# A change to a kernel

A Trainium2 kernel in Tile. Each change is traced through the code before it is run; then its result is given, and at the end why.

## The inputs

From the reference program:

~~~python
D_MODEL = 1024
BATCH = 1
SEQ = 1024
DEPTH = 1
CHUNK = 64
GMLP_BLOCK = 128
GMLP_GROUPS = 4
GMLP_GROUP_WIDTH = 128
GMLP_WIDTH = GMLP_GROUPS * GMLP_GROUP_WIDTH
MLA_HEADS = 8
QK_NOPE_DIM = 64
QK_ROPE_DIM = 32
QK_HEAD_DIM = QK_NOPE_DIM + QK_ROPE_DIM
V_HEAD_DIM = 64
Q_LORA_RANK = 256
KV_LORA_RANK = 128
MLA_WIDTH = MLA_HEADS * V_HEAD_DIM
MIX_WIDTH = GMLP_WIDTH + MLA_WIDTH
ROPE_THETA = 10000.0
Q_BLOCK = 128
IN_PROJ_OFFSETS = (512, 1024, 1280, 1408)
IN_PROJ_WIDTH = 1440
FFN_HIDDEN = 2816
RMS_EPS = 1e-6
kernel_name = "hybrid_gmlp_mla_macaron_block"
_first_inputs = setup_inputs
_narrow_inputs = setup_inputs
~~~

The reference program's inputs, by name, type and shape:

~~~text
x: float32 [1, 1024, 1024]
positions: int32 [1, 1024]
ffn1_norm: float32 [1, 1024]
ffn1_w_gate: float32 [1, 1024, 2816]
ffn1_w_up: float32 [1, 1024, 2816]
ffn1_w_down: float32 [1, 2816, 1024]
mix_norm: float32 [1, 1024]
w_in: float32 [1, 1024, 1440]
gmlp_v_norm: float32 [1, 4, 128]
gmlp_w_s: float32 [1, 4, 128, 128]
gmlp_b_s: float32 [1, 4, 128]
q_latent_norm: float32 [1, 256]
w_uq: float32 [1, 256, 768]
kv_latent_norm: float32 [1, 128]
w_ukv: float32 [1, 128, 1024]
q_head_norm: float32 [1, 96]
k_head_norm: float32 [1, 96]
gmlp_out_norm: float32 [1, 512]
mla_out_norm: float32 [1, 512]
w_out: float32 [1, 1024, 1024]
ffn2_norm: float32 [1, 1024]
ffn2_w_gate: float32 [1, 1024, 2816]
ffn2_w_up: float32 [1, 1024, 2816]
ffn2_w_down: float32 [1, 2816, 1024]
final_norm: float32 [1, 1024]
~~~

## The kernel

This version passes the check below. Parts that the changes do not touch are left out, as marked.

~~~python
# ... lines 1 to 4 stand in the diff
import concourse.tile as tile
from concourse import mybir
from concourse.masks import make_identity
F32 = mybir.dt.float32
F32R = mybir.dt.float32r
BF16 = mybir.dt.bfloat16
I32 = mybir.dt.int32
AF = mybir.ActivationFunctionType
# ... lines 13 to 16 left out
P = 128
D = 1024
KD = D // P
S = 1024
NT = S // P
FH = 2816
NF = FH // P
GW = 512
H = 8
DN, DR, DV = 64, 32, 64
DQ = DN + DR
QL, KL = 256, 128
LAT = QL + KL + DR
LATS = ((0, QL), (QL, QL + KL), (QL + KL, LAT))
EPS = 1e-6
QSCALE = float(np.float32(DQ) ** np.float32(-0.5))
# ... lines 33 to 36 left out
def pieces(value, bits, count):
    out = []
    for _ in range(count):
# ... lines 40 to 49 left out
        out.append(float(p))
        value -= p
    return out
def f(ap):
    return ap.bitcast(F32)
class View:
    __slots__ = ("buf",)
    def __init__(self, buf):
        self.buf = buf
    def __getitem__(self, index):
# ... lines 60 to 62 left out
    rearrange = bitcast = unsqueeze = to_broadcast = _same
class Recorder:
    def __init__(self, dry, step):
        self.dry, self.step = dry, step
    def __getattr__(self, name):
        def issue(*args, **kwargs):
            d = self.dry
# ... lines 70 to 76 stand in the diff
        self.clock, self.bufs = 0.0, {"sb": [], "ps": []}
        self.vector = self.scalar = self.gpsimd = self.sync = Recorder(self, 0.01)
        self.tensor = Recorder(self, 1.0)
    def take(self, space, shape, name, dt=F32):
        b = [int(np.prod(shape[1:])), self.clock, self.clock, name]
        self.bufs[space].append(b)
        return View(b)
    def const(self, shape, name, dt=F32):
        return View(None)
# ... lines 86 to 105 stand in the diff
    done = np.zeros(len(size), bool)
    for i in order:
        near = np.flatnonzero(done & (first <= last[i] + reach[i]) & (last >= first[i] - reach[i]))
        room = np.full(blocks, reach[i])
        for j in near:
            gap = max(first[i] - last[j], first[j] - last[i])
            s = room[at[j]:at[j] + size[j]]
            np.minimum(s, gap if gap > 0 else -1.0, out=s)
        w = np.lib.stride_tricks.sliding_window_view(room, size[i]).min(axis=1)
        best = w.max()
        if best <= 0:
            return at, i
        at[i] = np.flatnonzero(w == best)[0]
        done[i] = True
    return at, None
class Real:
# ... lines 122 to 128 stand in the diff
        self.drams = ctx.enter_context(tc.tile_pool(name="dram", bufs=1, space=DRAM))
        self.consts = ctx.enter_context(tc.tile_pool(name="cp", bufs=1))
        self.smalls = ctx.enter_context(tc.tile_pool(name="sp", bufs=6))
        pool = ctx.enter_context(tc.tile_pool(name="sb", bufs=1))
        self.floats, self.ring, self.end, self.gaps = floats, pool.ring(4 * floats), 0, 0
        self.banks = psum.tile([P, 8 * 512], F32, name="psum")
    def skip(self, floats):
        if floats > 0:
            self.gaps += 1
            self.ring.tile([P, floats], F32, name=f"gap{self.gaps}")
    def take(self, space, shape, name, dt=F32):
        i = self.made[space]
        self.made[space] += 1
        size = int(np.prod(shape[1:]))
        assert self.sizes[space][i] == size
        if space == "ps":
            o = self.at[space][i] * 512
            return self.banks[:, o:o + size * 512]
        o = self.at[space][i] * GRAIN
        if o < self.end:
            self.skip(self.floats - self.end)
            self.end = 0
        self.skip(o - self.end)
        self.end = o + -(-size // 8) * 8
        return self.ring.tile(shape, dt, name=name)
    def const(self, shape, name, dt=F32):
        return self.consts.tile(shape, dt, name=name)
    def small(self, shape, name):
        return self.smalls.tile(shape, F32, tag=f"s{shape[1]}", name=name)
    def dram(self, shape, name):
# ... lines 159 to 164 stand in the diff
        dry = Dry()
        block(dry, *args)
        block(Real(ctx, tc, dry, FLOATS), *args)
def block(nc, x, positions, ffn1_norm, ffn1_w_gate, ffn1_w_up,
          ffn1_w_down, mix_norm, w_in, gmlp_v_norm, gmlp_w_s, gmlp_b_s, q_latent_norm, w_uq,
          kv_latent_norm, w_ukv, q_head_norm, k_head_norm, gmlp_out_norm, mla_out_norm, w_out,
          ffn2_norm, ffn2_w_gate, ffn2_w_up, ffn2_w_down, final_norm, out):
    mm = nc.tensor.matmul
    x = x[0]
    out = out[0]
    def tile_(shape, name, dt=F32):
        return nc.take("sb", shape, name, dt)
    def big(name):
        return nc.take("ps", [P, 2], name)
    def bank(name):
        return nc.take("ps", [P, 1], name)
    def small(name, w=1):
        return nc.small([P, w], name)
    ident = nc.const([P, P], "ident")
    nc.identity(ident)
    fold = nc.const([P, 64], "fold")
# ... lines 186 to 196 stand in the diff
        r = small(f"r_{name}", w)
        nc.gpsimd.tensor_tensor(r, ms, mhalf[:, 0:w], op=ALU.pow)
        return r
    def rsqrt_table(ms, name, w, r=None):
        r = small(f"r_{name}", w) if r is None else r
        t = small(f"t_{name}", w)
        nc.scalar.activation(r, ms, AF.Sqrt)
# ... lines 204 to 206 left out
        nc.vector.scalar_tensor_tensor(r, t, 1.5, r, op0=ALU.add, op1=ALU.mult)
        return r
    def row_rstd(src, junk, name, count):
        ss = small(f"ss_{name}")
        nc.scalar.activation(junk, src, AF.Square, accum_out=ss)
        return rsqrt_mean(ss, name, 1, count)
    def split(src, hi, lo):
        nc.scalar.copy(hi, src)
        nc.vector.tensor_tensor(lo, src, f(hi), op=ALU.subtract)
    def split_scaled(src, scale, hi, lo):
        nc.scalar.activation(hi, src, AF.Copy, scale=scale)
        nc.vector.scalar_tensor_tensor(lo, src, scale, f(hi), op0=ALU.mult, op1=ALU.subtract)
    def transposed(src, name):
        halves = [bank(f"tp{i}_{name}") for i in range(2)]
        for k in range(KD):
            nc.tensor.transpose(halves[k // 4][:, (k % 4) * P:(k % 4 + 1) * P], src[:, k * P:(k + 1) * P], ident)
# ... lines 223 to 226 left out
    def rows(t):
        return slice(t * P, (t + 1) * P)
    def load(dst, src):
        nc.sync.dma_start(dst, src)
        return dst
    def q_split(src, shape, name):
        hi, lo = tile_(shape, f"{name}_h", F32R), tile_(shape, f"{name}_l", F32R)
        split(src, hi, lo)
        return hi, lo
    steps = []
    class Step:
# ... lines 238 to 241 left out
        def before(self, lead, fn, floor=0):
            self.pre.append((max(self.index - lead, floor), fn))
            return self
        def do(self, fn):
            self.works.append(fn)
            return self
    def run_steps():
        agenda = {}
        for st in steps:
            for i, fn in st.pre:
                agenda.setdefault(i, []).append(fn)
        for st in steps:
            for fn in agenda.get(st.index, ()):
                fn()
            for fn in st.works:
                fn()
    NU = NF // 2
    HALVES = ((0, 2), (2, 4))
    class XOps:
        def __init__(self, name):
            self.nm, self.b, self.ops = name, {}, {}
        def tile(self, i, xt, g):
            xn = tile_([P, D], f"xn{i}_{self.nm}")
            normed(xt, g, xn, f"{self.nm}{i}")
            hv = transposed(xn, f"{self.nm}{i}")
            n, c = i // 4, (i % 4) * P
            for k in range(2):
                if i % 4 == 0:
                    self.b[k, n] = tile_([P, 4, 512], f"b{k}{n}_{self.nm}")
                nc.scalar.copy(self.b[k, n][:, :, c:c + P], hv[k])
# ... lines 272 to 277 stand in the diff
            hi, lo = self.ops[key]
# ... lines 279 to 299 stand in the diff
    FIRST = ("P1", "P2", "P5")
    QUARTERS = {"A11": (0, 0), "A21": (0, 1), "A12": (1, 0), "A22": (1, 1)}
    ORDER_H = ("A11", "A12", "S4", "A22", "S1", "S2", "S3")
    LEAD_LOAD, LEAD_SUM, LEAD_SPLIT = 9, 3, 2
    class GateUp:
        def __init__(self, tag, xo, wg, wu, hd):
            self.tag, self.xo, self.hd = tag, xo, hd
            self.wv = [w.rearrange("(k p) f -> p k f", p=P) for w in (wg, wu)]
            self.raw, self.s, self.ops, self.pairs, self.ev, self.h = {}, {}, {}, {}, {}, {}
        def load(self, u, k):
            r = tile_([P, 8, 256], f"raw{k}_{self.tag}{u}")
            for m in range(2):
                load(r[:, 4 * m:4 * m + 4, :], self.wv[m][:, 4 * k:4 * k + 4, u * 256:(u + 1) * 256])
            self.raw[u, k] = r
        def value(self, u, key):
            if key[0] == "S":
                return self.s[u, key]
            k, j = QUARTERS[key]
            return self.raw[u, k][:, :, j * P:(j + 1) * P]
        def sum(self, u, d, x0, x1, op):
            t = self.s[u, d] = tile_([P, 8, P], f"{d}_{self.tag}{u}")
            nc.vector.tensor_tensor(t, self.value(u, x0), self.value(u, x1), op=op)
        def sums(self, u, which):
            if which == 0:
                self.sum(u, "S1", "A21", "A22", ALU.add)
                self.sum(u, "S2", "S1", "A11", ALU.subtract)
            else:
                self.sum(u, "S4", "A12", "S2", ALU.subtract)
                self.sum(u, "S3", "A11", "A21", ALU.subtract)
        def split(self, u, key):
            v = self.value(u, key)
            hi = tile_([P, 8, P], f"{key}h_{self.tag}{u}", F32R)
            lo = tile_([P, 8, P], f"{key}l_{self.tag}{u}", F32R)
            nc.scalar.copy(hi, v)
            nc.vector.tensor_tensor(lo, v, f(hi), op=ALU.subtract)
            self.ops[u, key] = hi, lo
        def product(self, u, pn, ka, kb, pair):
            nm = f"{self.tag}{u}"
# ... lines 338 to 341 left out
            for m in range(2):
                o = bk[:, m * 512:(m + 1) * 512]
                n = 0
                for k in range(4):
                    for lhs, rhs in ((wh, xh), (wh, xl), (wl, xh)):
                        mm(o, lhs[:, 4 * m + k, :], rhs[:, k, :], start=pn in FIRST and n == 0, stop=n == 11,
# ... lines 348 to 350 left out
            if pn in ("P1", "P6", "P5"):
                ev[u, pn] = tile_([P, D], f"{pn}_{nm}")
                nc.scalar.copy(ev[u, pn], bk)
                return
            hk = {"P2": "A11", "P7": "A22", "P3": "A21", "P4": "A12"}[pn]
            h[u, hk] = tile_([P, 512], f"h{hk}_{nm}")
            if pn == "P4":
                sg = tile_([P, 512], f"sg_{nm}")
                nc.scalar.activation(sg, bk[:, 0:512], AF.Silu)
                nc.vector.tensor_tensor(h[u, hk], bk[:, 512:D], sg, op=ALU.mult)
            else:
                c = ev[u, {"P2": "P1", "P7": "P5", "P3": "P6"}[pn]]
                nc.vector.tensor_tensor(c, bk, c, op=ALU.add)
                nc.scalar.activation(c[:, 0:512], c[:, 0:512], AF.Silu)
                nc.vector.tensor_tensor(h[u, hk], c[:, 0:512], c[:, 512:D], op=ALU.mult)
            if pn == "P3":
                self.hsum(u, "S1", "A21", "A22", ALU.add)
                self.hsum(u, "S2", "S1", "A11", ALU.subtract)
                self.hsum(u, "S3", "A11", "A21", ALU.subtract)
            if pn == "P4":
                self.hsum(u, "S4", "A12", "S2", ALU.subtract)
            for key in {"P2": ("A11",), "P7": ("A22",), "P3": ("S1", "S2", "S3"), "P4": ("A12", "S4")}[pn]:
                r = (ORDER_H.index(key) * NU + u) * P
                nc.sync.dma_start(self.hd[r:r + P, :], h[u, key])
# ... lines 375 to 388 stand in the diff
                st.before(LEAD_SPLIT, lambda u=u, ka=ka: self.split(u, ka), floor)
            return at
    EARLY = [(0, BY_NAME["P1"]), (0, BY_NAME["P2"]), (1, BY_NAME["P1"]), (1, BY_NAME["P2"])]
    GU_ORDER = EARLY + [(u, p) for u in range(NU) for p in PRODUCTS if (u, p) not in EARLY]
    DOWN = (("P3", "S4", "B22", "B"), ("P1", "A11", "B11", "A"), ("P2", "A12", "B21", "B"), ("P6", "S2", "T2", "A"),
            ("P5", "S1", "T1", "B"), ("P7", "S3", "T3", "A"), ("P4", "A22", "T4", "A"))
    DOWN_FIRST = ("P3", "P1", "P2", "P5")
    CHUNKS = ((0, 2), (2, 2), (4, 2), (6, 2), (8, 2), (10, 1))
    BLOCKS = {"B11": (0, 0), "B12": (0, 1), "B21": (1, 0), "B22": (1, 1)}
# ... lines 398 to 401 left out
    class Down:
# ... lines 403 to 406 left out
        def load_w(self, key, ci):
            (k, n), (u0, nu) = BLOCKS[key], CHUNKS[ci]
            t = self.b[key, ci] = tile_([P, nu, 512], f"w{key}_{self.tag}{ci}")
            load(t, self.wdv[:, u0:u0 + nu, k, n * 512:(n + 1) * 512])
        def load_h(self, key, ci):
            u0, nu = CHUNKS[ci]
            r = (ORDER_H.index(key) * NU + u0) * P
            t = self.a[key, ci] = tile_([P, nu, 512], f"a{key}_{self.tag}{ci}")
            load(t, self.hd[r:r + nu * P, :].rearrange("(u p) t -> p u t", p=P))
# ... lines 416 to 419 left out
        def sums_early(self, ci):
            b, nu = self.b, CHUNKS[ci][1]
            t3 = b["T3", ci] = tile_([P, nu, 512], f"T3_{self.tag}{ci}")
            nc.vector.tensor_tensor(t3, b["B22", ci], b["B12", ci], op=ALU.subtract)
            t1 = b["T1", ci] = b["B12", ci]
            nc.vector.tensor_tensor(t1, t1, b["B11", ci], op=ALU.subtract)
        def sums_late(self, ci):
            b, nu = self.b, CHUNKS[ci][1]
            t2 = b["T2", ci] = tile_([P, nu, 512], f"T2_{self.tag}{ci}")
            nc.vector.tensor_tensor(t2, b["B22", ci], b["T1", ci], op=ALU.subtract)
            t4 = b["T4", ci] = b["B21", ci]
            nc.vector.tensor_tensor(t4, t4, t2, op=ALU.subtract)
        def split_l(self, key, ci):
            v = self.a.pop((key, ci))
            hi = tile_([P, CHUNKS[ci][1], 512], f"a{key}h_{self.tag}{ci}", F32R)
            lo = tile_([P, CHUNKS[ci][1], 512], f"a{key}l_{self.tag}{ci}", F32R)
# ... lines 436 to 438 left out
        def split_r(self, key, ci):
            v = self.b[key, ci]
            shape = [P, CHUNKS[ci][1], 512]
            hi = tile_(shape, f"w{key}h_{self.tag}{ci}", F32R)
            lo = tile_(shape, f"w{key}l_{self.tag}{ci}", F32R)
# ... lines 444 to 446 left out
        def product(self, pn, ka, kb, group, ci):
# ... lines 448 to 450 left out
            last = pn == "P4"
# ... lines 452 to 457 left out
            for c, j, t in work:
                (hh, hl), (dh, dl) = self.l[ka, c], self.r[kb, c]
                tl = rows(t)
# ... lines 461 to 478 left out
        def steps(self):
            made = {}
            for pn, ka, kb, group in DOWN:
                for ci in range(6):
                    st = made[pn, ci] = Step(lambda a=(pn, ka, kb, group, ci): self.product(*a))
                    st.before(LEAD_H, lambda ka=ka, ci=ci: self.load_h(ka, ci))
                    if pn in ("P3", "P1", "P2"):
                        st.before(LEAD_WD, lambda kb=kb, ci=ci: self.load_w(kb, ci))
                    if pn == "P2":
                        st.before(4, lambda ci=ci: self.load_w("B12", ci))
                        st.do(lambda ci=ci: self.sums_early(ci))
                    if pn == "P6":
                        st.before(2, lambda ci=ci: self.sums_late(ci))
                    st.before(LEAD_DS, lambda ka=ka, kb=kb, ci=ci: (self.split_l(ka, ci), self.split_r(kb, ci)))
            made["P3", 2].do(lambda: self.load_x(0))
            made["P6", 0].do(lambda: self.load_x(1))
            return made
    x1d = nc.dram([S, D], "x1d")
    x2d = nc.dram([S, D], "x2d")
    yAd = nc.dram([S, GW], "yAd")
    hds = [nc.dram([7 * NU * P, 512], f"hd{i}") for i in range(2)]
    pos = nc.const([P, NT], "pos", I32)
    bT = nc.const([P, 4], "bT")
    cossin = nc.const([P, 2, NT, 16], "cossin")
    glat = nc.const([P, 3], "glat")
    gqcol = nc.const([P, 1], "gqcol")
    gkcol = nc.const([P, 1], "gkcol")
    def row_tile(src, name):
        return load(tile_([P, D], name), src)
    xo1 = XOps("f1")
# ... lines 509 to 525 stand in the diff
        nc.sync.dma_start(glat[:, 0:2], q_latent_norm[0].rearrange("(k p) -> p k", p=P))
        nc.sync.dma_start(glat[:, 2:3], kv_latent_norm[0].unsqueeze(1))
        nc.gpsimd.memset(gqcol, QSCALE)
        nc.gpsimd.memset(gkcol, 1.0)
        graw = small("graw", 2)
        nc.sync.dma_start(graw[0:DN, 0:1], q_head_norm[0][0:DN].unsqueeze(1))
        nc.sync.dma_start(graw[0:DN, 1:2], k_head_norm[0][0:DN].unsqueeze(1))
        nc.gpsimd.tensor_scalar(gqcol[0:DN], graw[0:DN, 0:1], QSCALE, None, op0=ALU.mult)
        nc.gpsimd.tensor_copy(gkcol[0:DN], graw[0:DN, 1:2])
        if True:
            inv = tile_([P, 16], "inv")
            for i, v in enumerate(INV_FREQ):
                nc.gpsimd.memset(inv[:, i:i + 1], v)
            posf = tile_([P, NT], "posf")
            nc.gpsimd.tensor_copy(posf, pos)
            a = tile_([P, NT, 16], "ang")
            nc.gpsimd.tensor_tensor(a, posf.unsqueeze(2).to_broadcast([P, NT, 16]),
                                    inv.unsqueeze(1).to_broadcast([P, NT, 16]), op=ALU.mult)
            k = tile_([P, NT, 16], "kk")
            for mult, bits, count in ((4096, 7, 8), (1, 12, 4)):
                period = TWO_PI * mult
                nc.vector.tensor_scalar(k, a, float(1 / period), MAGIC, op0=ALU.mult, op1=ALU.add)
                nc.vector.tensor_scalar(k, k, MAGIC, None, op0=ALU.subtract)
                for piece in pieces(period, bits, count):
                    nc.vector.scalar_tensor_tensor(a, k, -piece, a, op0=ALU.mult, op1=ALU.add)
            both = tile_([P, 2, NT, 16], "both")
            nc.vector.tensor_scalar(both[:, 1], a, PI_F, -PI_F, op0=ALU.min, op1=ALU.max)
            nc.vector.scalar_tensor_tensor(k, both[:, 1], -1.0, both[:, 1], op0=ALU.mult, op1=ALU.max)
            nc.vector.tensor_scalar(both[:, 0], k, -1.0, float(np.float32(np.pi / 2)), op0=ALU.mult, op1=ALU.add)
# ... lines 555 to 561 stand in the diff
    wiv = w_in[0].rearrange("(k p) c -> p k c", p=P)
    def load_in(key, j, c0, width):
        mx[key, "raw", j] = load(tile_([P, 4, width], f"raw_{key}{j}"), wiv[:, 4 * j:4 * j + 4, c0:c0 + width])
    def split_in(key, k, width):
        raw = mx[key, "raw", k // 2]
        mx[key].append(q_split(raw[:, 2 * (k % 2):2 * (k % 2) + 2, :], [P, 2, width], f"{key}{k}"))
    def project(ps, xm, ws):
        h, l = xm
        for k in range(KD):
            wh, wl = ws[k // 2]
            wh, wl = wh[:, k % 2, :], wl[:, k % 2, :]
            mm(ps, h[:, k, :], wh, start=k == 0, stop=False)
            mm(ps, h[:, k, :], wl, start=False, stop=False)
            mm(ps, l[:, k, :], wh, start=False, stop=k == KD - 1)
    def mix_gain():
        mx["gm"] = row_tile(mix_norm[0].partition_broadcast(P), "gmix")
    def mix_norm_tile(t):
# ... lines 579 to 584 left out
        for k in range(2):
            split(hv[k], xmh[:, 4 * k:4 * k + 4, :], xml[:, 4 * k:4 * k + 4, :])
# ... lines 587 to 590 left out
        ps = bank(f"vps{t}")
# ... lines 592 to 601 left out
        nc.vector.tensor_tensor(v3, v3, r.unsqueeze(2).to_broadcast([P, 4, P]), op=ALU.mult)
# ... lines 603 to 606 left out
        mx["at"] = [tile_([P, 4, LAT], f"at{i}") for i in range(2)]
# ... lines 608 to 610 left out
    def latent_in(t):
        ps = bank(f"aps{t}")
        project(ps[:, 0:LAT], mx["xm"][t], mx["wa"])
        at, ssl, rl = mx["at"][t // 4][:, t % 4, :], mx["ssl"][:, t], mx["rl"][:, t]
        nc.scalar.copy(at, ps[:, 0:LAT])
        jk = tile_([P, LAT], f"jk{t}")
        for i, (c0, c1) in enumerate(LATS):
            nc.scalar.activation(jk[:, c0:c1], at[:, c0:c1], AF.Square, accum_out=ssl[:, i:i + 1])
        ms = small(f"ms_c{t}", 2)
        for i, (c0, c1) in enumerate(LATS[0:2]):
# ... lines 621 to 636 left out
        nc.gpsimd.tensor_tensor(ta, src, cc, op=ALU.mult)
# ... lines 638 to 660 left out
    def key_rope(p):
        rr = tile_([P, 2, 2, DR], f"krt{p}")
        ts, kt = slice(2 * p, 2 * p + 2), mx["kt"]
        src = mx["at"][p // 2][:, 2 * (p % 2):2 * (p % 2) + 2, QL + KL:LAT]
# ... lines 665 to 674 left out
    def split_kv():
        raw = mx["raw_kv"]
        mx["wkv"] = [tile_([P, D], f"wkv_{n}", F32R) for n in "hl"]
        split_scaled(raw, glat[:, 2:3], *mx["wkv"])
    def out_gain():
        mx["goA"] = load(tile_([P, GW], "goA"), gmlp_out_norm[0].partition_broadcast(P))
    def u_tile(t):
        if t % 2 == 0:
            mx["u"][t // 2] = tile_([P, 2, GW], f"u{t // 2}")
        ps = bank(f"ups{t}")
        project(ps, mx["xm"][t], mx["wu"])
        nc.scalar.activation(mx["u"][t // 2][:, t % 2, :], ps, AF.Gelu_apprx_tanh)
    def mix_pair(p):
        (vh, vl), ws = mx["v"][p], mx["ws"]
        ps = big(f"mix{p}").rearrange("p (g t c) -> p g t c", g=4, t=2)
        for g in range(4):
            gs = slice(g * P, (g + 1) * P)
            mm(ps[:, g], ws[0][:, gs], vh[:, :, gs], start=True, stop=False)
            mm(ps[:, g], ws[0][:, gs], vl[:, :, gs], start=False, stop=False)
            mm(ps[:, g], ws[1][:, gs], vh[:, :, gs], start=False, stop=True)
        mx["mix", p] = ps
    def gmlp_pair(p):
        u, ps = mx["u"][p], mx.pop(("mix", p))
        for g in range(4):
            gs = slice(g * P, (g + 1) * P)
            nc.vector.scalar_tensor_tensor(u[:, :, gs], ps[:, g], bT[:, g:g + 1], u[:, :, gs],
                                           op0=ALU.add, op1=ALU.mult)
        for j in range(2):
            t = 2 * p + j
# ... lines 704 to 710 stand in the diff
        for k in range(3):
            nc.tensor.transpose(cps[:, k * P:(k + 1) * P], at[:, k * P:(k + 1) * P], ident)
        chl = tile_([P, 2, 3 * P], f"chl{t}", F32R)
        ch, cl = chl[:, 0], chl[:, 1]
        split(cps[:, 0:3 * P], ch, cl)
        mx["chl", t] = chl
    def latent_tile(t):
        chl, wuq, wkv = mx.pop(("chl", t)), mx["wuq"], mx["wkv"]
        ch, cl = chl[:, 0], chl[:, 1]
        qps = big(f"qps{t}").rearrange("p (a b) -> p a b", a=2)[:, :, 0:4 * DQ]
        for a in range(2):
            cs = slice(a * 4 * DQ, (a + 1) * 4 * DQ)
            for k in range(2):
                ks = slice(k * P, (k + 1) * P)
                mm(qps[:, a, :], ch[:, ks], wuq[k][0][:, cs], start=k == 0, stop=False)
                mm(qps[:, a, :], ch[:, ks], wuq[k][1][:, cs], start=False, stop=False)
                mm(qps[:, a, :], cl[:, ks], wuq[k][0][:, cs], start=False, stop=k == 1)
        kps = big(f"kps{t}")
        ks = slice(2 * P, 3 * P)
        for a in range(2):
            cs = slice(a * 512, (a + 1) * 512)
            mm(kps[:, cs], ch[:, ks], wkv[0][:, cs], start=True, stop=False)
# ... lines 733 to 740 stand in the diff
        ssq = small(f"ssq{t}", 16)
        rl = mx["rl"][:, t]
        split_scaled(kvh[:, :, DN:], rl[:, 1:2], v_t[:, :, 0:DV], v_t[:, :, DV:])
        nc.scalar.copy(k_t[:, :, 0:DN], kvh[:, :, 0:DN])
        nc.scalar.copy(q4, qps4)
        sk = tile_([P, H, DN], f"sk{t}")
        nc.scalar.activation(sk, k_t[:, :, 0:DN], AF.Square)
        nc.vector.tensor_reduce(ssq[:, 8:16], sk, axis=AX.X, op=ALU.add)
        for a in range(2):
            sq = tile_([P, 4, DQ], f"sq{t}_{a}")
            nc.scalar.activation(sq, q4[:, a], AF.Square)
            nc.vector.tensor_reduce(ssq[:, 4 * a:4 * a + 4], sq, axis=AX.X, op=ALU.add)
        nc.vector.tensor_scalar(ssq[:, 0:8], ssq[:, 0:8], rl[:, 2:3], EPS, op0=ALU.mult, op1=ALU.add)
        nc.vector.tensor_scalar(ssq[:, 8:16], ssq[:, 8:16], rl[:, 3:4], mx["ssl"][:, t, 2:3], op0=ALU.mult, op1=ALU.add)
        rr = rsqrt_table(ssq, f"qk{t}", 16)
        rs = small(f"rs_{t}", 16)
        for i in range(2):
            nc.vector.tensor_scalar(rs[:, 8 * i:8 * i + 8], rr[:, 8 * i:8 * i + 8], rl[:, i:i + 1], None, op0=ALU.mult)
        nc.vector.tensor_tensor(q_t, q_t, rs[:, 0:8].unsqueeze(2).to_broadcast([P, H, DQ]), op=ALU.mult)
        nc.vector.tensor_tensor(k_t[:, :, 0:DN], k_t[:, :, 0:DN], rs[:, 8:16].unsqueeze(2).to_broadcast([P, H, DN]),
                                op=ALU.mult)
        nc.gpsimd.tensor_tensor(k_t[:, :, DN:DQ], mx["krr"][:, t:t + 1, :].to_broadcast([P, H, DR]),
                                rr[:, 8:16].unsqueeze(2).to_broadcast([P, H, DR]), op=ALU.mult)
# ... lines 764 to 775 stand in the diff
    for t in range(4):
        steps[v0 - 5 + t].do(lambda t=t: mix_norm_tile(t))
    for t in range(4, NT):
        vs[t].before(4, lambda t=t: mix_norm_tile(t), v0)
# ... lines 780 to 787 stand in the diff
    vs[0].before(3, v_gain)
    sm["u0"].before(3, spatial_weights)
    sm["u1"].before(0, out_gain)
    sm["a0"].before(6, load_uq)
    sm["a0"].before(4, latent_setup)
    sm["a0"].before(4, load_kv)
    sm["a0"].before(1, split_uq)
    sm["a0"].before(1, split_kv)
    sm["a0"].before(0, rope_tables)
# ... lines 797 to 814 stand in the diff
        tl = slice(t * P, n)
        ps = bank(f"s{h}_{t}") if n <= 512 else big(f"s{h}_{t}")
# ... lines 817 to 827 stand in the diff
        nc.scalar.activation(pr[:, 0:n], ps[:, 0:n], AF.Exp, bias=nm, accum_out=mx["sum", h, t // 2][:, t % 2:t % 2 + 1])
        mx["p", h, t] = pr
    def score_pair(h, pi):
        mx["sum", h, pi] = small(f"rs{h}_{pi}", 2)
        for j in range(2):
            scores(h, 2 * pi + j)
    def transposed_p(h, pi):
# ... lines 835 to 837 left out
        for gi, (c0, c1) in enumerate(groups):
            ps = bank(f"pt{h}_{pi}_{c0}")
            hi = tile_([P, 512], f"ph{h}_{pi}_{c0}", F32R)
            lo = tile_([P, 512], f"pl{h}_{pi}_{c0}", F32R)
            o = 0
            if c0 > c1:
                nc.gpsimd.memset(f(hi[:, 0:P]), 0.0)
                nc.gpsimd.memset(f(lo[:, 0:P]), 0.0)
                o = P
            for i, (c, j) in enumerate(((c0, 0), (c0, 1), (c1, 0), (c1, 1))):
                if i * P >= o:
                    nc.tensor.transpose(ps[:, i * P:(i + 1) * P], prs[j][:, c * P:(c + 1) * P], ident)
            split(ps[:, o:], hi[:, o:], lo[:, o:])
            pts += [(c0, hi[:, 0:256], lo[:, 0:256]), (c1, hi[:, 256:512], lo[:, 256:512])]
# ... lines 852 to 855 left out
        for i, (c, hi, lo) in enumerate(pts):
# ... lines 857 to 861 left out
    def folded(h, pi):
# ... lines 863 to 869 left out
        nc.vector.tensor_tensor(mx["yB"][t // 4][:, t % 4:t % 4 + 2, h, :], yps[:, 0:2 * DV].rearrange("p (t d) -> p t d", t=2),
                                rinv.unsqueeze(2).to_broadcast([P, 2, DV]), op=ALU.mult)
    items = [(h, pi) for ps in ((0, 1), (2, 3)) for h in range(2) for pi in ps]
    items += [(h, pi) for h in range(2, H) for pi in range(NT // 2)]
# ... lines 874 to 876 left out
    att = {}
    for n in range(len(items) + D2):
        st = att[n] = Step()
        if n == 0:
            st.do(lambda: head_T(0, 0))
            st.do(lambda: head_T(1, 0))
        if n == 3:
            st.do(lambda: head_T(0, 1))
            st.do(lambda: head_T(1, 1))
        for op in ORDER:
            if op == "F" and D2 <= n:
                st.do(lambda i=items[n - D2]: folded(*i))
            if op == "P" and D1 <= n < len(items) + D1:
                st.do(lambda i=items[n - D1]: transposed_p(*i))
            if n < len(items):
                h, pi = items[n]
                if op == "S":
                    st.do(lambda h=h, pi=pi: score_pair(h, pi))
                if op == "T" and 0 < h < H - 1 and pi in TP:
# ... lines 896 to 901 stand in the diff
    def load_out(k):
        hi = tile_([P, D], f"woh{k}", F32R)
        lo = tile_([P, D], f"wol{k}", F32R)
        for e in range(2):
            es = slice(e * 512, (e + 1) * 512)
            raw = load(tile_([P, 512], f"raw_wo{k}_{e}"), wov[:, k, es])
            nc.scalar.copy(hi[:, es], raw)
            nc.gpsimd.tensor_tensor(lo[:, es], raw, f(hi[:, es]), op=ALU.subtract)
        wo[k] = (hi, lo)
    for k in range(KD):
        att[last - 3 + k // 2].before(0, lambda k=k: load_out(k))
    def out_gain_b():
        mx["goB"] = load(tile_([P, GW], "goB"), mla_out_norm[0].partition_broadcast(P))
    att[last].do(out_gain_b)
    def y_tile(t):
        y = tile_([P, D], f"y{t}")
        load(y[:, 0:GW], yAd[rows(t), :])
        ysrc = mx["yB"][t // 4][:, t % 4].rearrange("p h d -> p (h d)")
        r = row_rstd(ysrc, y[:, GW:], f"yb{t}", GW)
        nc.vector.scalar_tensor_tensor(y[:, GW:], ysrc, r, mx["goB"], op0=ALU.mult, op1=ALU.mult)
# ... lines 922 to 924 left out
        for k in range(2):
            split(hv[k], yh[:, 4 * k:4 * k + 4, :], yl[:, 4 * k:4 * k + 4, :])
        mx["y", t] = (yh, yl)
    xo2 = XOps("f2")
    def out_tile(t):
        x2 = row_tile(x1d[rows(t), :], f"x2_{t}")
        yh, yl = mx["y", t]
        pe = [bank(f"wo{t}_{e}") for e in range(2)]
        for k in range(KD):
            wh, wl = wo[k]
            for e in range(2):
                es = slice(e * 512, (e + 1) * 512)
                mm(pe[e], yh[:, k, :], wh[:, es], start=k == 0, stop=False)
                mm(pe[e], yh[:, k, :], wl[:, es], start=False, stop=False)
            for e in range(2):
                mm(pe[e], yl[:, k, :], wh[:, e * 512:(e + 1) * 512], start=False, stop=k == KD - 1)
# ... lines 941 to 947 stand in the diff
    att[last + 1].do(lambda: y_tile(0))
    att[last + 2].do(lambda: y_tile(1))
    ws_ = {t: Step(lambda t=t: out_tile(t)) for t in range(NT)}
    for t in range(2, NT):
# ... lines 952 to 965 stand in the diff
        nc.vector.tensor_tensor(mx["of", t][:, es], x3[:, es], mx["gf"][:, es], op=ALU.mult)
    def tail2(t, x3):
        mx["of", t] = tile_([P, D], f"o{t}")
        mx["ssf", t] = tile_([P, 2], f"ssf{t}")
        half_square(t, 1, x3)
    def finish2(t, x3):
        if t < 4:
# ... lines 973 to 977 left out
        nc.vector.tensor_tensor(tot, ss[:, 0:1], ss[:, 1:2], op=ALU.add)
        r = rsqrt_mean(tot, f"fin{t}", 1, D)
        nc.vector.tensor_scalar(o[:, 0:512], o[:, 0:512], r, None, op0=ALU.mult)
        nc.sync.dma_start(out[rows(t), 0:512], o[:, 0:512])
        nc.scalar.activation(o[:, 512:D], o[:, 512:D], AF.Copy, scale=r)
        nc.scalar.dma_start(out[rows(t), 512:D], o[:, 512:D])
    Down("b", hds[1], ffn2_w_down[0], x2d, finish2, tail2).steps()
# ... lines 985 to 989 left out
_OUTS = [((1, S, D), "float32")]
def kernel(**inputs):
    import concourse.bacc as bacc
# ... lines 993 to 995 left out
    for name in _INS:
        a = np.ascontiguousarray(inputs[name])
        arrays[f"in_{name}"] = a
        args.append(nc.dram_tensor(f"in_{name}", a.shape, mybir.dt.from_np(a.dtype), kind="ExternalInput").ap())
    for i, (shape, dtype) in enumerate(_OUTS):
        args.append(nc.dram_tensor(f"out_{i}", shape, mybir.dt.from_np(np.dtype(dtype)), kind="ExternalOutput").ap())
# ... lines 1002 to 1005 left out
~~~

## The check

Each version is built for the chip and then run in the instruction-level simulator with its race detector on. The run must end, and the outputs must be finite and agree with the reference within bounds. A version can fail by a data race, a semaphore race, a deadlock, NaN or inf, wrong values, a read of memory that it has not written, or a refusal by the build. The simulator fills memory that was never written with NaN and refuses most reads of bytes that still belong to an earlier tile. Tile gives a tile its slot at its first write; tiles of one tag take their slots in the order in which the code first writes them, while other ready work may be reordered; a deadlock over slots is found when the kernel is built. The race detector takes semaphore waits and drains, with what follows from them, as order. Queue order serves between TensorE's matmuls and transposes, except in the row-tile case below; on another engine it does not order a compute instruction's write after an earlier compute instruction's read, whatever the distance. It also counts as data races, when nothing orders them, two engines on one PSUM bank and 32-partition quadrant, reads included; two matmuls from different row tiles of one tiling mode into one bank and quadrant; and two Pool instructions in which different Q7 cores both read or both write the same 16 partitions, the cores being counted from each operand's start partition. A wait on an engine's compute instruction covers its earlier compute instructions. Most reads of SBUF or PSUM bytes last written under another tensor's name are refused, padding included.

## Change 1, to the kernel above

~~~diff
--- before.py
+++ after.py
@@ -1,4 +1,4 @@
-from contextlib import ExitStack
+from contextlib import ExitStack, nullcontext
 from fractions import Fraction
 import numpy as np
 import concourse.bass as bass
@@ -70,7 +70,7 @@
             d.clock += self.step
             for v in (*args, *kwargs.values()):
                 if isinstance(v, View) and v.buf is not None:
-                    v.buf[2] = d.clock
+                    v.buf[2] = max(v.buf[2], d.clock + (HOLD if name == "dma_start" else 0.0))
         return issue
 class Dry:
     def __init__(self):
@@ -86,20 +86,25 @@
     small = dram = const
     def identity(self, ap):
         pass
+    def after(self, *instructions):
+        return nullcontext()
+HOLD = 24.0
 GRAIN = 128
 REACH = 160.0
-def place(bufs, blocks, grain):
+def place(bufs, blocks, grain, in_time=False):
     n = len(bufs)
     size = [-(-b[0] // grain) for b in bufs]
     first = np.array([b[1] for b in bufs])
     last = np.array([b[2] for b in bufs])
-    reach = np.full(n, REACH)
-    order = sorted(range(n), key=lambda i: (-size[i] * (last[i] - first[i] + 30.0), i))
-    for _ in range(60):
+    reach = np.full(n, 1e9 if in_time else REACH)
+    weight = np.array(size) * (last - first + 30.0)
+    for _ in range(150):
+        order = sorted(range(n), key=lambda i: (first[i] if in_time else -weight[i], i))
         at, left = placed(order, size, first, last, reach, blocks)
         if left is None:
             return at.tolist()
         reach[(first <= last[left]) & (last >= first[left])] *= 0.6
+        weight[left] *= 1.5
     raise MemoryError(f"no room for {bufs[left]}")
 def placed(order, size, first, last, reach, blocks):
     at = np.full(len(size), -1)
@@ -122,7 +127,8 @@
     def __init__(self, ctx, tc, dry, floats):
         nc = self.nc = tc.nc
         self.vector, self.scalar, self.gpsimd, self.sync, self.tensor = nc.vector, nc.scalar, nc.gpsimd, nc.sync, nc.tensor
-        self.at = {"sb": place(dry.bufs["sb"], floats // GRAIN, GRAIN), "ps": place(dry.bufs["ps"], 8, 1)}
+        self.at = {"sb": place(dry.bufs["sb"], floats // GRAIN, GRAIN), "ps": place(dry.bufs["ps"], 8, 1, True)}
+        self.tc = tc
         self.sizes = {k: [b[0] for b in v] for k, v in dry.bufs.items()}
         self.made = {"sb": 0, "ps": 0}
         psum = ctx.enter_context(tc.tile_pool(name="psum", bufs=1, space=PSUM))
@@ -159,6 +165,11 @@
         return self.drams.tile(shape, F32, name=name)
     def identity(self, ap):
         make_identity(self.nc, ap)
+    def after(self, *instructions):
+        stack = ExitStack()
+        for i in instructions:
+            stack.enter_context(self.tc.issue_after(i.ins))
+        return stack
 FLOATS = 51 * 1024 - 512
 def tile_block(tc, *args):
     with ExitStack() as ctx:
@@ -186,11 +197,11 @@
     nc.vector.tensor_tensor(fold, ident[:, 0:64], ident[:, 64:128], op=ALU.add)
     mhalf = nc.const([P, 16], "mhalf")
     nc.gpsimd.memset(mhalf, -0.5)
-    mrow = nc.const([1, P], "mrow", BF16)
-    nc.gpsimd.memset(mrow, 0.0)
-    nc.gpsimd.memset(mrow[:, 0:64], 1.0)
-    mneg = nc.const([1, 64], "mneg", BF16)
-    nc.gpsimd.memset(mneg, -1e30)
+    spare = P - DQ
+    qmark, kmark = (nc.const([P, NT * spare], n) for n in ("qmark", "kmark"))
+    for mark, half, v in ((qmark, slice(0, 64), 1.0), (kmark, slice(64, P), -1e30)):
+        nc.gpsimd.memset(mark, 0.0)
+        nc.gpsimd.memset(mark[half, 0:(NT - 1) * (spare + 1) + 1:spare + 1], v)
     def rsqrt_mean(ss, name, w, count):
         ms = small(f"ms_{name}", w)
         nc.vector.tensor_scalar(ms, ss, 1.0 / count, EPS, op0=ALU.mult, op1=ALU.add)
@@ -272,6 +283,19 @@
             if i == 3:
                 self.split("B11", self.b[0, 0])
                 self.split("B21", self.b[1, 0])
+            if i >= 4:
+                self.second(i, slice(c, c + P))
+        def second(self, i, cs):
+            b11, b12, b21, b22 = (v[:, :, cs] for v in (self.b[0, 0], self.b[0, 1], self.b[1, 0], self.b[1, 1]))
+            if i == 4:
+                self.t3 = tile_([P, 4, 512], f"t3_{self.nm}")
+                self.ops["T2"] = [tile_([P, 4, 512], f"xT2{n}_{self.nm}", F32R) for n in "hl"]
+            t3, hi, lo = (v[:, :, cs] for v in (self.t3, *self.ops["T2"]))
+            t2 = tile_([P, 4, P], f"t2{i}_{self.nm}")
+            nc.vector.tensor_tensor(t3, b22, b12, op=ALU.subtract)
+            nc.vector.tensor_tensor(t2, t3, b11, op=ALU.add)
+            self.last = (nc.scalar.copy(hi, t2), nc.vector.tensor_tensor(lo, t2, f(hi), op=ALU.subtract))
+            nc.vector.tensor_tensor(b21, b21, t2, op=ALU.subtract)
         def split(self, key, src, parts=HALVES):
             if key not in self.ops:
                 self.ops[key] = [tile_([P, 4, 512], f"x{key}{n}_{self.nm}", F32R) for n in "hl"]
@@ -279,21 +303,17 @@
             for a, b in parts:
                 nc.scalar.copy(hi[:, a:b], src[:, a:b])
                 nc.vector.tensor_tensor(lo[:, a:b], src[:, a:b], f(hi[:, a:b]), op=ALU.subtract)
-        def sums(self):
-            b11, b12, b21, b22 = self.b[0, 0], self.b[0, 1], self.b[1, 0], self.b[1, 1]
-            t3 = tile_([P, 4, 512], f"t3_{self.nm}")
-            t2 = tile_([P, 4, 512], f"t2_{self.nm}")
-            for a, b in HALVES:
-                nc.vector.tensor_tensor(t3[:, a:b], b22[:, a:b], b12[:, a:b], op=ALU.subtract)
-                nc.vector.tensor_tensor(t2[:, a:b], t3[:, a:b], b11[:, a:b], op=ALU.add)
-                nc.vector.tensor_tensor(b21[:, a:b], b21[:, a:b], t2[:, a:b], op=ALU.subtract)
-                self.split("T2", t2, ((a, b),))
-            for a, b in HALVES:
-                nc.vector.tensor_tensor(b12[:, a:b], b12[:, a:b], b11[:, a:b], op=ALU.subtract)
-                self.split("T1", b12, ((a, b),))
-            self.split("T3", t3)
-            self.split("B22", b22)
-            self.split("T4", b21)
+        def rest(self, key):
+            with nc.after(*self.last):
+                self.rest_of(key)
+        def rest_of(self, key):
+            b11, b12 = self.b[0, 0], self.b[0, 1]
+            if key == "T1":
+                for a, b in HALVES:
+                    nc.vector.tensor_tensor(b12[:, a:b], b12[:, a:b], b11[:, a:b], op=ALU.subtract)
+                    self.split("T1", b12, ((a, b),))
+            else:
+                self.split(key, {"T3": self.t3, "B22": self.b[1, 1], "T4": self.b[1, 0]}[key])
     PRODUCTS = (("P1", "A11", "B11", "a"), ("P2", "A12", "B21", "b"), ("P6", "S2", "T2", "a"), ("P5", "S1", "T1", "c"),
                 ("P7", "S3", "T3", "a"), ("P3", "S4", "B22", "c"), ("P4", "A22", "T4", "a"))
     BY_NAME = {p[0]: p for p in PRODUCTS}
@@ -375,14 +395,15 @@
         def hsum(self, u, d, x0, x1, op):
             t = self.h[u, d] = tile_([P, 512], f"h{d}_{self.tag}{u}")
             nc.vector.tensor_tensor(t, self.h[u, x0], self.h[u, x1], op=op)
-        def steps(self, order, floor=0, loaded=()):
+        def steps(self, order, floor=0, loaded=(), load_at=()):
             at = {}
             for u, (pn, ka, kb, pair) in order:
                 st = at[u, pn] = Step(lambda u=u, a=(pn, ka, kb, pair): self.product(u, *a))
                 if pn == "P1":
                     for k in range(2):
                         if (u, k) not in loaded:
-                            st.before(LEAD_LOAD - k, lambda u=u, k=k: self.load(u, k))
+                            lead = st.index - load_at[u] if u < len(load_at) else LEAD_LOAD - k
+                            st.before(lead, lambda u=u, k=k: self.load(u, k))
                 if pn == "P6":
                     for which in range(2):
                         st.before(LEAD_SUM - which, lambda u=u, w=which: self.sums(u, w), floor)
@@ -509,17 +530,19 @@
     gu1 = GateUp("a", xo1, ffn1_w_gate[0], ffn1_w_up[0], hds[0])
     xts = [row_tile(x[rows(0), :], "xa0")]
     g1 = row_tile(ffn1_norm[0].partition_broadcast(P), "g1")
-    xts.append(row_tile(x[rows(1), :], "xa1"))
-    gu1.load(0, 0)
-    xts += [row_tile(x[rows(t), :], f"xa{t}") for t in (2, 3)]
-    gu1.load(0, 1)
+    xts += [row_tile(x[rows(t), :], f"xa{t}") for t in (1, 2, 3)]
+    for k in range(2):
+        gu1.load(0, k)
     xts += [row_tile(x[rows(t), :], f"xa{t}") for t in range(4, NT)]
     for t in range(4):
         xo1.tile(t, xts[t], g1)
     made = gu1.steps(GU_ORDER, loaded=((0, 0), (0, 1)))
     for i, j in ((4, 0), (5, 0), (6, 1), (7, 1)):
         steps[j].do(lambda i=i: xo1.tile(i, xts[i], g1))
-    steps[2].do(xo1.sums)
+    def rest(xo, at):
+        for key, j in (("T1", 2), ("T3", 3), ("B22", 3), ("T4", 4)):
+            steps[at + j].do(lambda key=key: xo.rest(key))
+    rest(xo1, 0)
     def rope_angles():
         nc.sync.dma_start(pos, positions[0].rearrange("(t p) -> p t", p=P))
         nc.sync.dma_start(bT, gmlp_b_s[0].rearrange("g p -> p g"))
@@ -555,7 +578,7 @@
             nc.scalar.activation(cossin, both, AF.Sin)
     made[2, "P1"].do(rope_angles)
     def finish1(t, x1):
-        nc.sync.dma_start(x1d[rows(t), :], x1)
+        nc.gpsimd.dma_start(x1d[rows(t), :], x1)
         mx["x", t] = x1
     down1 = Down("a", hds[0], ffn1_w_down[0], x, finish1).steps()
     mx = {"wv": [], "wa": [], "wu": [], "wuq": [], "v": [], "xm": {}, "u": {}, "q": {}, "k": {}, "vv": {}}
@@ -704,7 +727,7 @@
             ya = tile_([P, GW], f"ya{t}")
             r = row_rstd(u[:, j, :], ya, f"ya{t}", GW)
             nc.vector.scalar_tensor_tensor(ya, u[:, j, :], r, mx["goA"], op0=ALU.mult, op1=ALU.mult)
-            nc.sync.dma_start(yAd[rows(t), :], ya)
+            nc.gpsimd.dma_start(yAd[rows(t), :], ya)
     def latent_T(t):
         at = mx["at"][t // 4][:, t % 4, :]
         cps = bank(f"cps{t}")
@@ -733,8 +756,12 @@
             mm(kps[:, cs], ch[:, ks], wkv[1][:, cs], start=False, stop=False)
             mm(kps[:, cs], cl[:, ks], wkv[0][:, cs], start=False, stop=True)
         kvh = kps.rearrange("p (h c) -> p h c", h=H)
-        q_t = tile_([P, H, P], f"qn{t}", F32)[:, :, 0:DQ]
-        k_t = tile_([P, H, P], f"kn{t}", F32)[:, :, 0:DQ]
+        q_all = tile_([P, H, P], f"qn{t}")
+        k_all = tile_([P, H, P], f"kn{t}")
+        q_t, k_t = q_all[:, :, 0:DQ], k_all[:, :, 0:DQ]
+        for a, mark in ((q_all, qmark), (k_all, kmark)):
+            m = mark[:, t * spare:(t + 1) * spare].unsqueeze(1)
+            nc.gpsimd.tensor_copy(a[:, :, DQ:P], m.to_broadcast([P, H, spare]))
         v_t = tile_([P, H, 2 * DV], f"vv{t}", F32R)
         q4 = q_t.rearrange("p (a h) c -> p a h c", a=2)
         qps4 = qps.rearrange("p a (h c) -> p a h c", h=4)
@@ -764,12 +791,12 @@
         tab = tile_([P, 2, H, DR], f"rt{t}")
         rope(q_t[:, :, DN:DQ], q_t[:, :, DN:DQ], mx["ccq"][:, t:t + 1, :].to_broadcast([P, H, DR]),
              mx["snq"][:, t:t + 1, :].to_broadcast([P, H, DR]), tab[:, 0], tab[:, 1])
-        mx["q"][t], mx["k"][t], mx["vv"][t] = q_t, k_t, v_t
+        mx["q"][t], mx["k"][t], mx["vv"][t] = q_all, k_all, v_t
     vs = [Step(lambda t=t: v_tile(t)) for t in range(NT)]
     sm = {}
     works = {"u": u_tile, "m": mix_pair, "g": gmlp_pair, "a": latent_in, "k": key_rope, "c": latent_T, "l": latent_tile}
-    for ch in ("u0 u1 m0 g0 u2 u3 m1 g1 u4 u5 m2 g2 u6 u7 m3 g3 a0 c0 a1 k0 l0 c1 a2 l1 c2 a3 k1 l2 c3 a4 l3 c4 a5 k2 l4 "
-               "c5 a6 c6 a7 c7 k3 l5 l6 l7").split():
+    for ch in ("u0 u1 m0 g0 u2 u3 m1 g1 a0 c0 a1 k0 l0 u4 c1 a2 l1 c2 a3 k1 l2 u5 m2 c3 a4 l3 g2 c4 a5 k2 l4 u6 "
+               "c5 a6 c6 l5 a7 c7 k3 l6 u7 m3 l7").split():
         sm[ch] = Step(lambda f=works[ch[0]], n=int(ch[1]): f(n))
     v0 = vs[0].index
     vs[0].before(12, mix_gain)
@@ -780,8 +807,8 @@
     for j in range(2):
         vs[0].before(8 - j, lambda j=j: load_in("wv", j, GW, GW))
         sm["u0"].before(7 - j, lambda j=j: load_in("wu", j, 0, GW))
-        sm["a0"].before(13 - j, lambda j=j: load_in("wa", j, 2 * GW, LAT))
-    for k, (lv, lu, la) in enumerate(((4, 5, 10), (3, 5, 9), (2, 4, 8), (1, 3, 7))):
+        sm["a0"].before(9 - j, lambda j=j: load_in("wa", j, 2 * GW, LAT))
+    for k, (lv, lu, la) in enumerate(((4, 5, 7), (3, 5, 6), (2, 4, 5), (1, 3, 4))):
         vs[0].before(lv, lambda k=k: split_in("wv", k, GW))
         sm["u0"].before(lu, lambda k=k: split_in("wu", k, GW))
         sm["a0"].before(la, lambda k=k: split_in("wa", k, LAT))
@@ -797,18 +824,18 @@
     sm["l7"].do(lambda: mx.__setitem__("yB", [tile_([P, 4, H, DV], f"yB{i}") for i in range(2)]))
     def head_T(h, half):
         if half == 0:
-            mx["qk", h] = [tile_([DQ, S], f"{n}{h}", F32R) for n in ("qh", "ql", "kh", "kl")]
+            mx["qk", h] = [tile_([P, S], f"{n}{h}", F32R) for n in ("qh", "ql", "kh", "kl")]
         tiles = mx["qk", h]
         ps = big(f"T{h}_{half}")
         cs = slice(half * 512, (half + 1) * 512)
         for i, (src, col) in enumerate(((mx["q"], gqcol), (mx["k"], gkcol))):
             for t in range(4):
-                nc.tensor.transpose(ps[0:DQ, i * 512 + t * P:i * 512 + (t + 1) * P], src[4 * half + t][:, h, :], ident)
+                nc.tensor.transpose(ps[:, i * 512 + t * P:i * 512 + (t + 1) * P], src[4 * half + t][:, h, :], ident)
         for i, col in enumerate((gqcol, gkcol)):
             hi, lo = tiles[2 * i], tiles[2 * i + 1]
-            pv = ps[0:DQ, i * 512:(i + 1) * 512]
-            nc.scalar.activation(hi[:, cs], pv, AF.Copy, scale=col[0:DQ])
-            nc.vector.scalar_tensor_tensor(lo[:, cs], pv, col[0:DQ], f(hi[:, cs]), op0=ALU.mult, op1=ALU.subtract)
+            pv = ps[:, i * 512:(i + 1) * 512]
+            nc.scalar.activation(hi[:, cs], pv, AF.Copy, scale=col)
+            nc.vector.scalar_tensor_tensor(lo[:, cs], pv, col, f(hi[:, cs]), op0=ALU.mult, op1=ALU.subtract)
     def scores(h, t):
         qh, ql, kh, kl = mx["qk", h]
         n = (t + 1) * P
@@ -817,11 +844,9 @@
         for c0 in range(0, n, 512):
             c1 = min(max(n, c0 + 256), c0 + 512)
             cs = slice(c0, c1)
-            last = n <= c0 + 512
             mm(ps[:, cs], qh[:, tl], kh[:, cs], start=True, stop=False)
             mm(ps[:, cs], qh[:, tl], kl[:, cs], start=False, stop=False)
-            mm(ps[:, cs], ql[:, tl], kh[:, cs], start=False, stop=not last)
-        mm(ps[:, n - 64:n], mrow, mneg, start=False, stop=True)
+            mm(ps[:, cs], ql[:, tl], kh[:, cs], start=False, stop=True)
         nm = small(f"nm{h}_{t}")
         nc.vector.tensor_reduce(nm, ps[:, 0:n], axis=AX.X, op=ALU.max, negate=True)
         pr = tile_([P, n], f"p{h}_{t}")
@@ -896,6 +921,7 @@
                     st.do(lambda h=h, pi=pi: head_T(h + 1, pi - TP[0]))
             if op == "W" and D1 <= n < len(items) + D1:
                 st.do(lambda i=items[n - D1]: weighted(*i))
+    att[0].do(lambda: gmlp_pair(3))
     wov = w_out[0].rearrange("(k p) e -> p k e", p=P)
     wo = {}
     last = len(items) - 1
@@ -941,7 +967,7 @@
         for e in range(2):
             es = slice(e * 512, (e + 1) * 512)
             nc.vector.tensor_tensor(x2[:, es], pe[e], x2[:, es], op=ALU.add)
-        nc.sync.dma_start(x2d[rows(t), :], x2)
+        nc.gpsimd.dma_start(x2d[rows(t), :], x2)
         if t == 0:
             mx["g2"] = row_tile(ffn2_norm[0].partition_broadcast(P), "g2")
         xo2.tile(t, x2, mx["g2"])
@@ -952,14 +978,14 @@
         ws_[t].before(2, lambda t=t: y_tile(t), ws_[0].index)
     base2 = len(steps)
     gu2 = GateUp("b", xo2, ffn2_w_gate[0], ffn2_w_up[0], hds[1])
-    gu2.steps(GU_ORDER)
-    steps[base2 + 1].do(xo2.sums)
+    gu2.steps(GU_ORDER, base2, load_at=(base2 - 1, base2))
+    rest(xo2, base2)
     def normalized(t, x3):
         if t == 0:
             mx["gf"] = row_tile(final_norm[0].partition_broadcast(P), "gf")
         o = tile_([P, D], f"o{t}")
         normed(x3, mx["gf"], o, f"fin{t}")
-        nc.sync.dma_start(out[rows(t), :], o)
+        nc.gpsimd.dma_start(out[rows(t), :], o)
     def half_square(t, e, x3):
         es = slice(e * 512, (e + 1) * 512)
         nc.scalar.activation(tile_([P, 512], f"jf{t}{e}"), x3[:, es], AF.Square, accum_out=mx["ssf", t][:, e:e + 1])
~~~

### Trace

1. The hunks in order.
 - Import of `nullcontext`.
 - Dry `issue`: a `dma_start` holds its SBUF buffers for 24 more clock units.
 - `place`: `in_time` mode for PSUM, 150 tries, weights that grow. Also `HOLD`, `Dry.after`, `Real.after`.
 - `mrow`, `mneg` removed; consts `qmark`, `kmark` of [128, 256] fp32 added.
 - `XOps`: `sums` becomes `second` (tiles 4 to 7) and `rest`.
 - `GateUp.steps`: `load_at`. First loads of x reordered; `rest(xo1, 0)`.
 - Stores of x1d, yAd, x2d and one `out` store move to `gpsimd`.
 - `latent_tile`: columns 96:128 of `qn`/`kn` filled; whole tiles kept.
 - Order of `sm` and leads of `wa` changed; `gmlp_pair(3)` moved to `att[0]`.
 - `head_T`: 128 rows; `scores` loses the mask matmul.
 - `gu2.steps` gets floor `base2` and `load_at`.

2. The mask. `spare` is 32. The slice `0:232:33` names columns 0, 33, 66, ..., 231, which is 32t + t, so block t has its mark at local column t. `qmark` has 1.0 there on partitions 0:64, `kmark` has -1e30 on 64:128. For query tile 0 and key tile 0 the extra dot term is nonzero only for rows 0:64 against columns 64:128. Tile 3 uses row 96+3, tile 7 uses row 96+7. For different tiles the rows differ and the term is 0 times a finite number. The removed matmul added -1e30 to rows 0:64 of `ps[:, n - 64:n]`, the same rectangle.

3. Does the gain scaling spoil it? `gqcol` is memset to QSCALE on all 128 partitions and `gkcol` to 1.0; only 0:64 is overwritten. Row 96+t gives about 0.102 × -1e30 = -1e29, finite in fp32, and the low parts are smaller still. `Exp` gives 0. For a masked row the maximum comes from its unmasked columns. Every row keeps at least 64 of those.

4. Who writes columns 96:128 before `transpose(..., src[4 * half + t][:, h, :], ident)`? The two `nc.gpsimd.tensor_copy(a[:, :, DQ:P], ...)`, under the names `qn{t}` and `kn{t}`, which the transpose reads. [P,1,32] broadcast to [P,8,32] matches. Columns 0:96 keep their old writers through `q_t`, `k_t`. The output [128, 512] per side is one bank each of a `big`. All 128 rows of `qh`..`kl` are then written, and `col` covers 128 partitions.

5. `scores`: for n = 128, c1 is 256 and the group is start, middle, stop in one bank. For n = 640 the second pass is 512:768, with keys of tile 5, written by `head_T(h, 1)`. Both chunks now end in `stop=True`. With K = 128 all matmuls use the full row span, so no second row tile enters the bank.

6. Pool writes of `kmark`. The full memset has core 4 on partitions 64:80; the memset at `slice(64, P)` starts at 64, so its core 0 is on those. The Trainium skill's GPSIMD page says consecutive Pool instructions are no barrier between cores, so a completion wait is required. The two writes overlap in one tile, and Tile's WAW tracking is stated together with generation of all semaphores. With that wait ordering holds, and the later `tensor_copy` from start 0 is a RAW dependency on both. `qmark` starts at 0 both times, so the cores match. This is closed by tracking, not by queue order, and remains a small residue.

7. Const space in bytes per partition. Ring: 51,712 × 4 = 206,848. Printed consts now: ident 512, fold 256, mhalf 64, marks 2,048, pos 32, bT 32, cossin 1,024, glat, gqcol, gkcol 96: 4,064. Smalls, six slots: widths 1, 2, 4 at 192 each and 16 at 384: 960. Sum 211,872, against about 208 KiB. It leaves about 1,000, room for a few more narrow widths.

8. `second`. For i = 4, c = 0: b12 and b22 columns 0:128 were just copied; b11 and b21 columns come from tile 0. t3 = b22 - b12, t2 = t3 + b11, T2 split, then b21 -= t2. Does this destroy B21? Its split was traced at i == 3 and its reads are tracked as WAR. i = 7 does columns 384:512. b12 is changed only in `rest("T1")` at step 2, while tiles 6 and 7 run in step 1. T3 and B22 come in step 3, T4 in step 4.

9. Who reads them first? Steps 0 to 3 are P1, P2 of u = 0, 1. Step 4 is P6 with T2, 5 is T1, 6 is T3, 7 is B22, 8 is T4. Each is made earlier. The same offsets hold from `base2`. `self.last` holds a ScalarE and a VectorE instruction; `issue_after` adds backward edges on their own engines, so no cycle follows. In the dry pass the values are None and `Dry.after` ignores them.

10. `gu2` loads. u = 0: P1 at index base2, lead 1, loaded at base2-1. Its split is at max(base2-2, base2) = base2. u = 1: P1 at base2+2, lead 2, load at base2; its split is also at base2, but the load is registered first in `st.pre`. u = 2: P1 at base2+14, lead 9 or 8, loads at base2+5 and +6. Sums for u = 0 are at base2+1 and +2. No value is read before its load.

11. The `sm` order. a0 is index 8 after u0. `wa` loads fall at -1 and 0; splits at 1, 2, 3, 4, with raw 1 loaded at 0. c_t follows a_t throughout; k0 follows a1, k1 a3, k2 a5, k3 a7. l0 and l1 follow k0, l2 and l3 k1, l4 and l5 k2, l6 and l7 k3. g2 follows u4, u5, m2. `gmlp_pair(3)` follows u6, u7, m3, and `y_tile(6)` is far later.

12. PSUM over this order. mix3 holds 2 banks through l7, whose qps and kps take 4: 6 of 8. At `att[0]` a `big` and a score buffer join it. mix2 with l3, cps and aps also stays within 8. In time order each buffer takes the longest-free window; a failure shrinks `reach` towards first fit. Same-bank accesses are all in one tensor `psum`, which Tile serialises.

13. SBUF near l5, in floats: q, k, v of 6 tiles 18,432; xm7 2,048; wu 8,192; wa 6,656; wuq 3,072; wkv 2,048; at1 1,664; u3 1,024; v3 2,048; ws 1,024; rope tables and goA about 2,050. That is about 48,300, plus about 3,300 of temporaries, under 51,712. It is tight, and `HOLD` lengthens loaded buffers. Whether the packing succeeds in 150 tries cannot be formed from the page; no printed total exceeds the room.

14. Stores on `gpsimd` are fp32 to fp32, so no cast. The Trainium skill's DMA page says issuing queue does not order a dependent DMA; the later loads from x1d, yAd, x2d are ordered by Tile's tracking of those DRAM tiles through completion semaphores. The buffers stay SBUF tiles, never PSUM.

15. Weighing. No certain fault was found. Most exposed are the tight packing in step 13 (build refusal) and the Pool overlap in step 6. The riskiest new read is the transpose of columns 96:128, closed by `nc.gpsimd.tensor_copy(a[:, :, DQ:P], m.to_broadcast([P, H, spare]))`. The forecast is a pass.

Verdict before the run: it passes the check (chance of passing: 77 in 100).

### Result

The version passed the check. It also gave the right result on a Trainium2 chip.

## Why change 1 passed

A near version produced NaN or inf:

~~~text
NonfiniteError: yAd_88 has 65536 nan elements, 100%
~~~

From that version to this one:

~~~diff
--- before.py
+++ after.py
@@ -922,4 +922,5 @@
             if op == "W" and D1 <= n < len(items) + D1:
                 st.do(lambda i=items[n - D1]: weighted(*i))
+    att[0].do(lambda: gmlp_pair(3))
     wov = w_out[0].rearrange("(k p) e -> p k e", p=P)
     wo = {}
~~~

`gmlp_pair(3)` is where this could most easily have broken. The new `sm` string holds `u7 m3 l7` but no `g3`, so it computes mix pair 3 without evacuating it. The work moves to `att[0].do(lambda: gmlp_pair(3))`. That call pops `("mix", 3)`, forms `ya6` and `ya7`, and stores them with `nc.gpsimd.dma_start(yAd[rows(t), :], ya)`. Later `y_tile(t)` loads `yAd[rows(t), :]`, so the writer is traced before the reader.

The near version differs only by that line. Rows 768 to 1023 of `yAd` then have no writer. The message's 65536 elements at 100% equal 128 × 512, one row tile. The likely read is the load in `y_tile(6)`, the first of the two; the message names only `yAd_88`.

The deciding rule comes from the stated check: memory never written is NaN. What a chip would read in those rows is not shown; the near version has no chip result here. The mask is kept by the Pool copies into `a[:, :, DQ:P]`, which fill columns 96:128 before the transposes.

The trace in hindsight. The forecast was right. Step 11 decided it: `gmlp_pair(3)` follows `u6`, `u7` and `m3`, and `y_tile(6)` comes later. It did not say that the line is the only writer of the last 256 rows. Step 5 is true but incomplete at "with keys of tile 5": 512:768 holds tiles 4 and 5, both written by `head_T(h, 1)`. Step 12 is false at "a `big` and a score buffer join it": `att[0]` has two bigs, `T0_0` and `T1_0`, and two score banks, `s0_0` and `s0_1`, before `gmlp_pair(3)`. Step 13 rested partly on left-out lines and an estimate of temporaries; the pass settles that both spaces could be packed. In step 6 the simulator pass reports no Pool race; the correct chip run gives the right result but does not by itself prove that order.

To carry over. When a change takes a stage out of a schedule string and issues it elsewhere, check that every index still has its call, and that the call stands after its inputs and before the first load of the rows it stores.
